# Two four-branch attention layers, then an FFN, mixer and FFN block

A Trainium2 kernel in raw Bass, and a series of changes to it. Each change is traced through the code, then its result is given.

The kernel keeps the residual `XT` in SBUF and runs two attention layers, an FFN, a mixer of eight turns, and a second FFN. The sync engine loads weight panels into two `RAW` slots, and GpSimd writes them into `WP`. The scalar engine writes operands into `XP[:, 0]`, and the vector engine's `low` writes `XP[:, 1]`; in this version both index the same float32 bytes, as do the two members of each `parts` pair, and `product` is one float32 matmul. The tensor engine accumulates into four PSUM pairs `PP`, which the scalar and vector engines empty. Explicit semaphores order everything: `panel_loaded` and `panel_split` for panels, `hi_done` and `x_split` for operands, `tile_ready` and `tile_taken` for PSUM, and a step counter such as `pool_step` behind each `chained` call.

## The inputs

The reference program's inputs, by name, type and shape:

~~~text
x: float32 [1, 1024, 1024]
mem: float32 [1, 256, 1024]
positions: int32 [1, 1024]
w_in: float32 [2, 1024, 2912]
rel_bias: float32 [2, 4, 257]
mla_q_norm: float32 [2, 192]
w_uq: float32 [2, 192, 384]
mla_kv_norm: float32 [2, 128]
w_ukv: float32 [2, 128, 512]
swa_sinks: float32 [2, 4]
w_mem_kv: float32 [2, 1024, 512]
w_out: float32 [2, 1024, 1024]
ln_gain: float32 [2, 1024]
ln_bias: float32 [2, 1024]
norm_ffn1_2: float32 [1, 1024]
w_ffn1_gu_2: float32 [1, 1024, 5632]
w_ffn1_down_2: float32 [1, 2816, 1024]
norm_mix_2: float32 [1, 1024]
w_in_2: float32 [1, 1024, 7168]
conv_w_2: float32 [1, 4, 1024]
conv_b_2: float32 [1, 1024]
lru_w_gates_2: float32 [1, 2, 2, 16, 64, 64]
lru_b_gates_2: float32 [1, 2, 2, 1024]
lru_lambda_2: float32 [1, 2, 1024]
q_norm_2: float32 [1, 64]
k_norm_2: float32 [1, 64]
rel_pos_bias_2: float32 [1, 16, 15, 31]
w_out_2: float32 [1, 1024, 1024]
norm_ffn2_2: float32 [1, 1024]
w_ffn2_gu_2: float32 [1, 1024, 5632]
w_ffn2_down_2: float32 [1, 2816, 1024]
~~~

## The kernel

This version passes the check below. Parts that the changes do not touch are left out, as marked.

~~~python
from contextlib import ExitStack
import numpy as np
import concourse.bass as bass
from concourse import mybir
F32 = mybir.dt.float32
I32 = mybir.dt.int32
PART = mybir.dt.float32
ACT = mybir.ActivationFunctionType
ALU = mybir.AluOpType
AX = mybir.AxisListType
P = 128
D = 1024
T = 1024
KT = D // P
TT = T // P
HALF = 512
LAYERS = 2
NEG = -1e30
ALPHA = (2.0 * LAYERS) ** 0.25
HD = 64
MLA_SCALE = 96 ** -0.5
Q_RANK = 192
D_FF = 2816
FT = D_FF // P
FF_GROUPS = ((0, 8), (8, 8), (16, 6))
LRU_C = 8.0
ARENA = 29184
REL_KEYS = 640
GRID = 64
NA_M = 16
NA_INNER = 9
LAYER_PANELS = (
# ... lines 33 to 38 left out
NPANEL_LAYER = len(LAYER_PANELS)
PANEL_COLS = {"un0": 256, "un1": 256, "ur": 256, "uk0": 128, "uk1": 128, "uv0": 128, "uv1": 128}
NPANEL_FFN = 2 * FT + 8 * len(FF_GROUPS)
MIX_PANELS = ["xr", "gr", "ga", "q", "k", "v", "gb", "gates"]
L_COLS = {"ln_g": (0, 8), "ln_b": (8, 8), "qn0": (16, 1), "qn1": (17, 1), "kvn": (18, 1), "sink": (19, 4)}
NL_COLS = 23
S_COLS = {"n1": (0, 8), "nm": (8, 8), "n2": (16, 8), "qn": (24, 1), "kn": (25, 1)}
NS_COLS = 26
NM_COLS = 11
# ... lines 48 to 80 left out
def mixer_rows(qb):
    r = 2 * qb
    first = min(max(r - 4, 0), 8)
    last = min(max(r + 1 - 4, 0), 8) + 7
    return first, last - first + 1
LAYER_UNITS, LAYER_CHUNKS = make_units(layer_specs())
# ... lines 87 to 106 left out
MIX_UNITS, MIX_CHUNKS = mixer_units()
LAYER_TILES = (
# ... lines 109 to 115 left out
MIX_TILES = ["xr", "gr", "ga", "q", "k", "ss_q", "ss_k", "v", "gb", "gate0", "gate1", "gate2", "gate3"]
TILE_SECTIONS = [("layers", LAYERS, len(LAYER_TILES)), ("rms1", 1, 1), ("gu1", FT // 2, 4), ("down1", 2, 4),
                 ("rmsm", 1, 1), ("mix", 8, len(MIX_TILES)), ("out", 1, 8),
                 ("rms2", 1, 1), ("gu2", FT // 2, 4), ("down2", 2, 4)]
PANEL_SECTIONS = [("layers", LAYERS, NPANEL_LAYER), ("gu1", FT // 2, 4), ("down1", 2, 12),
                  ("mix", 8, 8), ("out", 1, 8), ("gu2", FT // 2, 4), ("down2", 2, 12)]
def tile_bases():
    base, table = [0] * 4, {}
    for name, turns, n in TILE_SECTIONS:
        per = [len(range(s, n, 4)) for s in range(4)]
        table[name] = (list(base), per)
        base = [b + turns * p for b, p in zip(base, per)]
    return table
def panel_bases():
    base, table = 0, {}
    for name, turns, n in PANEL_SECTIONS:
        table[name] = (base, n)
        base += turns * n
    return table
TILE_BASE, PANEL_BASE = tile_bases(), panel_bases()
def tiles_before(section, turn, t):
    base, per = TILE_BASE[section]
    return turn * per[t % 4] + (base[t % 4] + t // 4)
def panels_before(section, turn, n):
    base, per = PANEL_BASE[section]
    return turn * (per // 2) + (base // 2 + n // 2)
NUL, NUM = len(LAYER_UNITS), len(MIX_UNITS)
def build(nc, io):
    ctx = ExitStack()
    with ctx:
        def sb(name, shape, dt=F32):
            return ctx.enter_context(nc.sbuf_tensor(name, shape, dt))
        def sem(name):
            return ctx.enter_context(nc.semaphore(name))
        XT = sb("residual", [P, KT * T])
        XP_ = sb("operand", [P, KT * T], PART)
        XP = XP_[:, :].rearrange("p (o k) -> p o k", o=1).to_broadcast([P,2,KT*T])
        RAW = sb("panel_raw", [P, 2, 1024])
        WP_ = sb("panel_parts", [P, 2, 1024], PART)
        WP = WP_[:, :].rearrange("p s (o k) -> p s o k", o=1).to_broadcast([P,2,2,1024])
        STAT = sb("stats", [P, 2 * T])
        ARE = sb("arena", [P, ARENA])
        ident = sb("ident", [P, P])
        ones = sb("ones", [P, P])
        swap = sb("swap", [P, 2, P])
        O_sb = sb("o_norm", [P, 2, P])
        LC = sb("layer_cols", [P, NL_COLS])
        SC = sb("second_cols", [P, NS_COLS])
        MCA = sb("mix_cols_all", [P, 8, NM_COLS])
        DECA = sb("decay_all", [P, 8, 4])
        MC = sb("mix_cols", [P, NM_COLS])
        DEC = sb("decay", [P, 4])
        RC = sb("rope_cols", [P, 4])
        negsink = sb("negsink", [P, 4])
        NM = sb("neg_max", [P, 4])
        RS = sb("row_sum", [P, 4])
        ES = sb("sink_exp", [P, 4])
        RI = sb("row_inv", [P, 4])
        tiny = sb("tiny", [P, 64])
        zero = RC[:, 3:4]
        head_ones = sb("head_ones", [P, P])
        def arena(start, cols):
            assert start + cols <= ARENA, (start, cols)
            return ARE[:, start:start + cols]
        def parts(start, cols):
            v = arena(start, cols)
            return v, v
        G = arena(0, 8 * T)
        QK = arena(8192, 8 * T)
        V = arena(16384, 2048)
        PB = [arena(18432 + 1024 * s, 1024) for s in range(2)]
        PT = [arena(20480 + 1024 * s, 1024) for s in range(2)]
        BIAS = arena(22528, 4 * REL_KEYS)
        COS64, SIN64, COS32, SIN32 = (arena(25088 + 1024 * n, 1024) for n in range(4))
        KVN = parts(22528, T)
        SQ_Q = [QK[:, 7 * T:8 * T], QK[:, 6 * T:7 * T]]
        SQ_KV = PT[1]
        QN = (STAT[:, :], STAT[:, :])
        MEMRAW = QK[:, 4 * T:6 * T]
        MEMP = parts(8192 + 6 * T, 2 * T)
        AP_ = parts(0, FT * T)
        SIL = [arena(22528 + 1024 * s, 1024) for s in range(2)]
        AF = [arena(24576 + 1024 * s, 1024) for s in range(2)]
        SQ = [arena(26624 + 1024 * s, 1024) for s in range(2)]
        YP = parts(0, KT * T)
        QM, KM, GB = (arena(8192 + 1024 * n, 1024) for n in range(3))
        VM = arena(11264, 1024)
        BE = arena(12288, 2 * NA_M * GRID)
        BI = arena(14336, 2 * NA_INNER * GRID)
        PBM = [arena(15488 + 640 * s, 640) for s in range(2)]
        PTM = [arena(16768 + 640 * s, 640) for s in range(2)]
        CMASK = arena(18048, GRID)
        XR = arena(18112, 1032)
        XC = arena(19144, 1024)
        XCP = parts(20168, 1024)
        TMP_M = arena(20168, 1024)
        RF, IF, RB, IB, GR, SGA, AD = (arena(21192 + 1024 * n, 1024) for n in range(7))
        PP = [ctx.enter_context(nc.psum_tensor(f"pair{n}", [P, 1024], F32)) for n in range(4)]
        PTB = [PP[2][:, 0:512], PP[2][:, 512:1024]]
        OB = [PP[3][:, 0:512], PP[3][:, 512:1024]]
# ... lines 216 to 252 left out
        act_split = sem("act_split")
        dve_waited = sem("dve_waited")
        pe_waited = sem("pe_waited")
        dve_step = sem("dve_step")
# ... lines 257 to 281 left out
        def tview(base, k):
            return base[:, k * T:(k + 1) * T]
        def geometry(u):
            if u.branch == "n":
                nk = u.nr * GRID
            else:
                nk = len(u.kts) * P
            return nk, [min(P, nk - P * j) for j in range(len(u.kts))]
# ... lines 290 to 317 left out
        def pbuf(u):
            return (PBM if u.branch == "n" else PB)[u.n % 2]
        def ptbuf(u):
            return (PTM if u.branch == "n" else PT)[u.n % 2]
        def gate_of(u):
            cols = slice(u.qb * P, (u.qb + 1) * P)
            if u.branch == "n":
                return GB[:, cols]
            return tview(G, {"a": 0, "b": 2, "c": 4, "m": 6}[u.branch] + u.pair)[:, cols]
# ... lines 327 to 350 left out
            def count(self, n):
                return self.ub + n
            def pair_count(self, v):
                return self.vb + v
            def chunk_count(self, bank, n):
                return self.cb[bank] + n
            def last_chunk(self, n):
                u = self.units[n - self.first]
                bank, use, _, _ = u.chunks[-1]
                return bank, self.chunk_count(bank, use + 1)
        def branch_units(b):
            return [u for u in LAYER_UNITS if u.branch == b]
        @block.sync
        def _(sp):
            def panel(section, turn, n, src, cols=1024):
                s = n % 2
                sp.wait_ge(panel_split[s], panels_before(section, turn, n))
                sp.dma_start(RAW[:, s, 0:cols], src).then_inc(panel_loaded[s], 16)
            for dst, name in ((ident, "ident"), (ones, "ones"), (swap, "swap"), (SC, "scols"),
                              (MCA, "mcols"), (RC, "rope_cols"), (head_ones, "head_ones")):
                sp.dma_start(dst[:], io[name]).then_inc(const_loaded, 16)
            sp.dma_start(STAT[:, 0:T].bitcast(I32), io["positions"].to_broadcast([P, T])).then_inc(const_loaded, 16)
            for k in range(KT):
                sp.dma_start(tview(XT, k), io["xT"][:, k, :]).then_inc(x_loaded, 16)
            with sp.Fori(0, LAYERS) as l:
                for n in range(4):
                    panel("layers", l, n, io["wl"][l, n])
                sp.wait_ge(x_split, l * 16 + 8)
                sp.dma_start(BIAS.rearrange("p (h k) -> p h k", h=4), io["rel"][l]).then_inc(bias_loaded, 16)
                sp.dma_start(LC[:], io["lcols"][l]).then_inc(cols_loaded, 16)
                sp.dma_start(MEMRAW.rearrange("p (k m) -> p k m", k=KT), io["memT"]).then_inc(mem_loaded, 16)
                for n in range(4, NPANEL_LAYER):
                    c = PANEL_COLS.get(LAYER_PANELS[n], 1024)
                    panel("layers", l, n, io["wl"][l, n][:, 0:c], c)
            def ffn(idx):
                with sp.Fori(0, FT // 2) as i:
                    for j in range(4):
                        panel(f"gu{idx}", i, j, io[f"wgu{idx}"][i, j])
                with sp.Fori(0, 2) as i:
                    for j in range(12):
                        c = FF_GROUPS[j % 3][1] * P
                        panel(f"down{idx}", i, j, io[f"wdn{idx}"][i, j][:, 0:c], c)
            ffn(1)
            sp.wait_ge(tile_taken[3], tiles_before("down1", 2, 3))
            sp.dma_start(CMASK, io["cmask"]).then_inc(const_loaded, 16)
            with sp.Fori(0, 8) as i:
                sp.wait_ge(max_ready, LAYERS * NUL + i * NUM)
# ... lines 398 to 410 left out
        def _(pool):
            steps = [0]
            def chained(ins):
                steps[0] += 1
                ins.then_inc(pool_step, 1)
                pool.wait_ge(pool_step, steps[0])
            def restart():
                pool.sem_clear(pool_step)
                steps[0] = 0
            def panel(section, turn, n, cols, used):
                s = n % 2
                pool.wait_ge(panel_loaded[s], (panels_before(section, turn, n) + 1) * 16)
                if used is not None:
                    pool.wait_ge(*used)
                chained(nc.gpsimd.tensor_tensor(WP[:, s, 0, 0:cols], RAW[:, s, 0:cols],
                                                zero.to_broadcast([P, cols]), ALU.add))
                nc.gpsimd.tensor_tensor(WP[:, s, 1, 0:cols], RAW[:, s, 0:cols], zero.to_broadcast([P, cols]),
                                        ALU.add).then_inc(panel_split[s], 1)
            def tile_done(section, turn, t):
                return tile_ready[t % 4], tiles_before(section, turn, t) + 1
            def turn_before(section, turn, t):
                base, per = TILE_BASE[section]
                assert t // 4 + 1 == per[t % 4]
                return tile_ready[t % 4], turn * per[t % 4] + base[t % 4]
            pool.wait_ge(const_loaded, 16 * 8)
            with pool.Fori(0, LAYERS) as l:
                restart()
                for n, name in enumerate(LAYER_PANELS):
                    if n >= 2:
                        used = tile_done("layers", l, layer_t[LAYER_PANELS[n - 2]])
                    else:
                        used = turn_before("layers", l, layer_t[LAYER_PANELS[n - 2]])
                    panel("layers", l, n, PANEL_COLS.get(name, 1024), used)
                    if name == "ag1":
                        pool.wait_ge(mem_loaded, l * 16 + 16)
                        chained(nc.gpsimd.tensor_tensor(MEMP[0], MEMRAW, zero.to_broadcast([P, 2 * T]), ALU.add))
                        nc.gpsimd.tensor_tensor(MEMP[1], MEMRAW, zero.to_broadcast([P, 2 * T]), ALU.add).then_inc(mem_split, 1)
            def ffn(idx):
                with pool.Fori(0, FT // 2) as i:
                    restart()
                    for j in range(4):
                        if j >= 2:
                            used = tile_done(f"gu{idx}", i, j - 2)
                        else:
                            used = turn_before(f"gu{idx}", i, j + 2)
                        panel(f"gu{idx}", i, j, 1024, used)
                for t in (2, 3):
                    pool.wait_ge(tile_ready[t], tiles_before(f"gu{idx}", FT // 2, t))
                with pool.Fori(0, 2) as i:
                    restart()
                    for j in range(12):
                        o = j - 2
                        before = (idx - 1) * 16 + 8 * i
                        if o < 0:
                            used = ((down_used, before) if o % 3 != 2
                                    else turn_before(f"down{idx}", i, 3))
                        elif o % 3 == 2:
                            used = tile_done(f"down{idx}", i, o // 3)
                        else:
                            used = (down_used, before + 2 * (o // 3) + o % 3 + 1)
                        panel(f"down{idx}", i, j, FF_GROUPS[j % 3][1] * P, used)
# ... lines 472 to 475 left out
            with pool.Fori(0, 8) as i:
                restart()
                names = MIX_PANELS
                for j in range(8):
# ... lines 480 to 486 left out
                    if j == 2:
                        pool.wait_ge(mix_bias_loaded, i * 16 + 16)
                        pool.wait_ge(const_loaded, 16 * 9)
                        pool.wait_ge(max_ready, LAYERS * NUL + i * NUM)
                        for h in range(2):
# ... lines 492 to 509 left out
        @block.tensor
        def _(pe):
            def acquire(section, turn, t):
                pe.wait_ge(tile_taken[t % 4], tiles_before(section, turn, t))
                return PP[t % 4]
            def weights(section, turn, n):
                pe.wait_ge(panel_split[n % 2], panels_before(section, turn, n) + 1)
                return WP[:, n % 2, 0], WP[:, n % 2, 1]
            def product(out, stat, mov, first, last):
                return nc.tensor.matmul(out, stat[0], mov[0], start=first, stop=last)
            def pick(pair, rows, cols):
                return pair[0][rows, cols], pair[1][rows, cols]
            ALL = slice(0, P)
            def across(dst, w, mov, nk, ready=None, width=T, w0=0, rows=None):
                for c in range(0, width, HALF):
                    n = min(HALF, width - c)
                    for k in range(nk):
                        if ready is not None and c == 0:
                            pe.wait_ge(x_split, ready + (k + 1))
                        r = ALL if rows is None else rows[k]
                        last = product(dst[:, c:c + n], pick(w, r, slice(w0 + k * P, w0 + (k + 1) * P)),
                                       pick(mov, r, slice(k * width + c, k * width + c + n)), k == 0, k == nk - 1)
                return last
            def down(dst, w, mov, nk, tokens=TT, width=T):
                for tt in range(tokens):
                    for k in range(nk):
                        last = product(dst[:, tt * P:(tt + 1) * P],
                                       pick(mov, ALL, slice(k * width + tt * P, k * width + (tt + 1) * P)),
                                       pick(w, ALL, slice(k * P, (k + 1) * P)), k == 0, k == nk - 1)
                return last
            def plain(dst, stat, mov, k0=0, k1=P, first=True, last=True):
                for c in (0, HALF):
                    m = nc.tensor.matmul(dst[:, c:c + HALF], stat[k0:k1], mov[k0:k1, c:c + HALF], start=first, stop=last)
                return m
            xp = (XP[:, 0], XP[:, 1])
            def attention(units, turn, mixer=False):
                a = Attention(units, turn, mixer)
                n0, n1 = units[0].n, units[-1].n + 1
# ... lines 548 to 557 left out
                def transposes(n):
# ... lines 559 to 561 left out
                    for bank, use, c0, nc_ in u.chunks:
                        pe.wait_ge(pt_taken[bank], a.chunk_count(bank, use))
                        if rows[c0] < P:
                            pe.sem_inc(pe_waited, 1)
                        for j in range(nc_):
                            r = rows[c0 + j]
# ... lines 568 to 584 left out
                def outputs(v):
                    pe.wait_ge(o_normed, a.pair_count(v + 1))
                    nc.tensor.transpose(OB[v % 2][:, P:2 * P], O_sb[:, v % 2], ident[:]).then_inc(ot_ready, 1)
                scores(n0)
                scores(n0 + 1)
# ... lines 590 to 598 left out
            def all_gated(a_count):
                pe.wait_ge(gated, a_count)
            pe.wait_ge(const_loaded, 16 * 8)
            with pe.Fori(0, LAYERS) as l:
                pn = [0]
                def tile(name):
                    return acquire("layers", l, layer_t[name])
                def done(m, name):
                    m.then_inc(tile_ready[layer_t[name] % 4], 1)
                def wpanel():
                    pn[0] += 1
                    return weights("layers", l, pn[0] - 1)
                def taken(name):
                    t = layer_t[name]
                    pe.wait_ge(tile_taken[t % 4], tiles_before("layers", l, t) + 1)
                def ends(last):
                    t1 = layer_t[last]
                    for t in range(max(0, t1 - 3), t1 + 1):
                        taken(LAYER_TILES[t])
# ... lines 618 to 638 left out
                for name in ("mq0", "mq1", "mg0", "mg1"):
                    dst, w = tile(name), wpanel()
                    done(across(dst, w, xp, KT), name)
                pe.wait_ge(mem_split, l + 1)
                for name in ("mk0", "mk1"):
                    dst, w = tile(name), wpanel()
# ... lines 645 to 691 left out
            def rms(section, n):
                dst = acquire(section, 0, 0)
                pe.wait_ge(sums_ready, S0 + n + 1)
                plain(dst, ones, STAT[:, 0:T]).then_inc(tile_ready[0], 1)
            def ffn(idx, xbase):
                with pe.Fori(0, FT // 2) as i:
                    for j in range(4):
                        dst = acquire(f"gu{idx}", i, j)
                        w = weights(f"gu{idx}", i, j)
                        across(dst, w, xp, KT, ready=xbase if j == 0 else None).then_inc(tile_ready[j], 1)
                pe.wait_ge(act_split, FT * idx)
                with pe.Fori(0, 2) as i:
                    for j in range(4):
                        dst = acquire(f"down{idx}", i, j)
                        for g, (k0, nk) in enumerate(FF_GROUPS):
                            w = weights(f"down{idx}", i, 3 * j + g)
                            for c in (0, HALF):
                                for k in range(nk):
                                    m = product(dst[:, c:c + HALF], pick(w, ALL, slice(k * P, (k + 1) * P)),
                                                pick(AP_, ALL, slice((k0 + k) * T + c, (k0 + k) * T + c + HALF)),
                                                g == 0 and k == 0, g == 2 and k == nk - 1)
                            m.then_inc(tile_ready[j] if g == 2 else down_used, 1)
# ... lines 714 to 716 left out
            with pe.Fori(0, 8) as i:
                pn2 = [0]
                def mtile(name):
                    return acquire("mix", i, mix_t[name])
                def mdone(m, name):
                    m.then_inc(tile_ready[mix_t[name] % 4], 1)
                def mpanel():
                    pn2[0] += 1
                    return weights("mix", i, pn2[0] - 1)
                pe.wait_ge(gated, i * (NUM // 2) + LAYERS * NUL // 2)
                for name in ("xr", "gr", "ga", "q", "k"):
                    dst, w = mtile(name), mpanel()
                    mdone(across(dst, w, xp, KT, ready=X0 + 8 if name == "xr" else None), name)
                for n, name in enumerate(("ss_q", "ss_k")):
                    dst = mtile(name)
                    pe.wait_ge(mix_sq, 2 * i + n + 1)
                    for c in (0, HALF):
                        m = nc.tensor.matmul(dst[:, c:c + HALF], head_ones[:], (RF, IF)[n][:, c:c + HALF], start=True, stop=True)
                    mdone(m, name)
                dst, w = mtile("v"), mpanel()
                mdone(down(dst, w, xp, KT), "v")
                dst, w = mtile("gb"), mpanel()
                mdone(across(dst, w, xp, KT), "gb")
                w = mpanel()
                for g in range(4):
                    dst = mtile(f"gate{g}")
                    pe.wait_ge(conv_split, i + 1)
# ... lines 744 to 757 left out
        def _(act):
            steps = [0]
            def chained(ins):
                steps[0] += 1
                ins.then_inc(act_step, 1)
                act.wait_ge(act_step, steps[0])
            def restart():
                act.sem_clear(act_step)
                steps[0] = 0
            def copy(dst, src, scale=1.0):
                return nc.scalar.activation(dst, src, ACT.Copy, scale=scale)
            def ready(section, turn, t):
                act.wait_ge(tile_ready[t % 4], tiles_before(section, turn, t) + 1)
                return PP[t % 4]
            def inverse_root(v, y, section, turn, t):
                act.wait_ge(tile_taken[t % 4], tiles_before(section, turn, t) + 1)
                chained(nc.scalar.activation(y, v, ACT.Ln))
                nc.scalar.activation(y, y, ACT.Exp, scale=-0.5).then_inc(guess, 1)
            def attention(units, turn, mixer=False):
                a = Attention(units, turn, mixer)
                n0, n1 = units[0].n, units[-1].n + 1
# ... lines 779 to 802 left out
                                    act.wait_ge(values_ready, a.count(u.n - 1))
                                r = rows[c0]
                                copy(ptbuf(u)[0:r, c0 * P:(c0 + nc_) * P], PTB[0][0:r, 0:nc_ * P]).then_inc(pt_taken[0], 1)
            for k in range(KT):
                act.wait_ge(x_loaded, 16 * KT)
                copy(XP[:, 0, k * T:(k + 1) * T], tview(XT, k)).then_inc(hi_done, 1)
            for n, (cos, sin) in enumerate(((COS64, SIN64), (COS32, SIN32))):
                act.wait_ge(rope_arg, n + 1)
                chained(nc.scalar.activation(cos, sin, ACT.Abs))
                act.wait_ge(const_loaded, 16 * 8)
                chained(nc.scalar.activation(cos, cos, ACT.Sin, scale=-1.0, bias=RC[:, 2:3]))
                nc.scalar.activation(sin, sin, ACT.Sin).then_inc(rope_tab, 1)
            with act.Fori(0, LAYERS) as l:
                restart()
                def take(name):
                    return ready("layers", l, layer_t[name])
                def freed(ins, name):
                    ins.then_inc(tile_taken[layer_t[name] % 4], 1)
                def v_tile(name, c0, width, tokens=TT):
                    src = take(name)[:, 0:tokens * P].rearrange("p (t c) -> p t c", c=P)
                    dst = V[:, 0:tokens * 256].rearrange("p (t c) -> p t c", c=256)[:, :, c0:c0 + P]
                    freed(copy(dst, src), name)
                def gate_tile(name, g):
                    freed(nc.scalar.activation(tview(G, g), take(name)[:, :], ACT.Silu), name)
# ... lines 827 to 865 left out
                for n, (dst, src, r) in enumerate(((QN[0][:, 0:T], PB[0], P), (QN[0][:, T:2 * T], PB[1], 64), (KVN[0], PT[0], P))):
                    act.wait_ge(normed_b, l * 3 + n + 1)
                    copy(dst[0:r], src[0:r]).then_inc(b_hi, 1)
                act.wait_ge(b_split, l * 3 + 3)
                for n in range(2):
# ... lines 871 to 882 left out
                for k in range(KT):
                    copy(XP[:, 0, k * T:(k + 1) * T], tview(G, k)).then_inc(hi_done, 1)
                for k in range(KT):
                    act.wait_ge(centered, l * 8 + k + 1)
# ... lines 887 to 890 left out
                for k in range(KT):
                    act.wait_ge(scaled, l * 8 + k + 1)
                    chained(nc.scalar.activation(tview(XT, k), tview(XT, k), ACT.Identity,
                                                 scale=LC[:, k:k + 1], bias=LC[:, 8 + k:9 + k]))
                    copy(XP[:, 0, k * T:(k + 1) * T], tview(XT, k)).then_inc(hi_done, 1)
            def rms(section, n):
                for k in range(KT):
                    if k >= 2:
                        act.wait_ge(sq_used, 8 * LAYERS + 8 * n + k - 1)
                    nc.scalar.activation(SQ[k % 2], tview(XT, k), ACT.Square).then_inc(sq_ready, 1)
                inverse_root(SIL[0], SIL[1], section, 0, 0)
                for k in range(KT):
                    act.wait_ge(h_ready, 8 * n + k + 1)
                    copy(XP[:, 0, k * T:(k + 1) * T], SQ[k % 2]).then_inc(hi_done, 1)
            def ffn(idx):
                with act.Fori(0, FT // 2) as i:
                    for j in range(2):
                        nc.scalar.activation(SIL[j], ready(f"gu{idx}", i, 2 * j)[:, :], ACT.Silu).then_inc(tile_taken[2 * j], 1)
                        act.wait_ge(tile_taken[2 * j + 1], tiles_before(f"gu{idx}", i, 2 * j + 1) + 1)
                        copy(AP_[0][:, bass.ds((i * 2 + j) * T, T)], AF[j]).then_inc(act_hi, 1)
            rms("rms1", 0)
            ffn(1)
            for j in range(4):
                act.wait_ge(tile_taken[j], tiles_before("down1", 2, j))
            rms("rmsm", 1)
            e8 = tiny[:, 0:16].rearrange("p (m d) -> p m d", m=8)
            act.wait_ge(const_loaded, 16 * 9)
            chained(nc.scalar.activation(e8, MCA[:, :, 9:11], ACT.Abs))
            chained(nc.scalar.activation(e8, e8, ACT.Exp, scale=-1.0))
            nc.scalar.activation(e8, e8, ACT.Ln, bias=1.0).then_inc(decay_in, 1)
            with act.Fori(0, 8) as i:
                restart()
                def mtake(name):
                    return ready("mix", i, mix_t[name])
                def mfreed(ins, name):
                    ins.then_inc(tile_taken[mix_t[name] % 4], 1)
# ... lines 927 to 931 left out
                for n, name in enumerate(("q", "k")):
                    src = mtake(name)
                    copy((QM, KM)[n], src[:, :])
                    nc.scalar.activation((RF, IF)[n], src[:, :], ACT.Square).then_inc(mix_sq, 1)
                    act.wait_ge(mix_sq, 2 * i + n + 1)
                    chained(copy(tiny[:, 16:17], NM[:, 0:1]) if False else nc.scalar.activation(tiny[:, 16:17], RC[:, 2:3], ACT.Copy))
# ... lines 938 to 955 left out
                act.wait_ge(y_ready, i + 1)
                copy(YP[0][:, bass.ds(i * T, T)], RF).then_inc(y_hi, 1)
            for t in range(8):
                act.wait_ge(tile_taken[t % 4], tiles_before("out", 0, t) + 1)
# ... lines 960 to 962 left out
        def _(dve):
            steps = [0]
            V_ = nc.vector
            def chained(ins):
                steps[0] += 1
                ins.then_inc(dve_step, 1)
                dve.wait_ge(dve_step, steps[0])
            def restart():
                dve.sem_clear(dve_step)
                steps[0] = 0
            def tt(out, a, b, op):
                return V_.tensor_tensor(out, a, b, op)
            def stt(out, a, s, b, op0, op1):
                return V_.scalar_tensor_tensor(out=out, in0=a, scalar=s, in1=b, op0=op0, op1=op1)
            def ready(section, turn, t):
                dve.wait_ge(tile_ready[t % 4], tiles_before(section, turn, t) + 1)
                return PP[t % 4]
            def low(n_hi, dst, src, hi, sem_hi=None, sem_out=None):
                dve.wait_ge(hi_done if sem_hi is None else sem_hi, n_hi)
                tt(dst, src, hi, ALU.max).then_inc(x_split if sem_out is None else sem_out, 1)
            def variance(v, section, turn, t, n, eps):
                V_.tensor_scalar(v, ready(section, turn, t)[:, :], 1.0 / n, eps, ALU.mult, ALU.add)\
                  .then_inc(tile_taken[t % 4], 1)
            def refine(v, y, tmp, n_guess):
                dve.wait_ge(guess, n_guess)
                chained(tt(tmp, y, y, ALU.mult))
                chained(stt(tmp, tmp, -0.5, v, ALU.mult, ALU.mult))
                chained(stt(y, tmp, 1.5, y, ALU.add, ALU.mult))
            def attention(units, turn, mixer=False):
                a = Attention(units, turn, mixer)
                n0, n1 = units[0].n, units[-1].n + 1
                def row_max(n):
                    u = units[n - n0]
                    nk, _ = geometry(u)
                    dve.wait_ge(scores_ready, a.count(n + 1))
                    S = PP[n % 2]
                    nm = NM[:, n % 4:n % 4 + 1]
                    bias = bias_of(u)
                    if bias is not None:
                        if n >= n0 + 2:
                            bank, cnt = a.last_chunk(n - 2)
                            dve.wait_ge(pt_full[bank], cnt)
                        dve.sem_inc(dve_waited, 1)
                        V_.tensor_tensor_reduce(out=pbuf(u)[:, 0:nk], in0=S[:, 0:nk], in1=bias, scale=-1.0, scalar=3e38,
                                                op0=ALU.add, op1=ALU.min, accum_out=nm).then_inc(max_ready, 1)
                        return
                    masks = []
                    if u.branch == "b" or (u.branch == "c"):
                        masks.append((slice(0, 64), slice(nk - 64, nk)))
                    if u.branch == "c" and u.qb > 0:
                        masks.append((slice(64, 128), slice(0, 64)))
                    for r, c in masks:
# ... lines 1015 to 1033 left out
                def normalise(v):
# ... lines 1035 to 1040 left out
                    tt(O_sb[:, v % 2].rearrange("p (h d) -> p h d", h=2),
                       OB[v % 2][:, 0:P].rearrange("p (h d) -> p h d", h=2),
                       RI[:, s:s + 2].rearrange("p (h o) -> p h o", o=1).to_broadcast([P, 2, HD]), ALU.mult).then_inc(o_normed, 1)
                def gate(v):
                    u = units[2 * v - n0]
                    dve.wait_ge(ot_ready, a.pair_count(v + 1))
                    tt(gate_of(u), OB[v % 2][:, P:2 * P], gate_of(u), ALU.mult).then_inc(gated, 1)
                for n in range(n0, n1 + 4):
# ... lines 1049 to 1054 left out
                    if (n - n0) % 2 == 0 and n - 4 >= n0 and n - 3 < n1:
                        gate((n - 4) // 2)
            dve.wait_ge(const_loaded, 16 * 8)
            pos = STAT[:, T:2 * T]
            k_, r_ = PB[0], PB[1]
            chained(V_.tensor_copy(pos, STAT[:, 0:T].bitcast(I32)))
            MAGIC = 1.5 * 2.0 ** 23
# ... lines 1062 to 1064 left out
            PI = float(np.nextafter(np.float32(np.pi), np.float32(0)))
            for n, sin in enumerate((SIN64, SIN32)):
# ... lines 1067 to 1069 left out
                for c in (C1, C2, C3):
                    chained(stt(r_, k_, -c, r_, ALU.mult, ALU.add))
                V_.tensor_scalar(sin, r_, PI, -PI, ALU.min, ALU.max).then_inc(rope_arg, 1)
                dve.wait_ge(rope_arg, n + 1)
            dve.wait_ge(rope_tab, 2)
            for k in range(KT):
                low(k + 1, XP[:, 1, k * T:(k + 1) * T], tview(XT, k), XP[:, 0, k * T:(k + 1) * T])
            with dve.Fori(0, LAYERS) as l:
                restart()
                def take(name):
                    return ready("layers", l, layer_t[name])
                def slot_sem(name):
                    return tile_taken[layer_t[name] % 4]
                def rotate(q, name, cos, sin, rows=slice(0, P)):
                    tmp = PB[1] if name == "swap_q" else PT[1]
                    tt(tmp[rows], take(name)[rows, :], sin[rows], ALU.mult).then_inc(slot_sem(name), 1)
                    chained(tt(q[rows], q[rows], cos[rows], ALU.mult))
                    dve.wait_ge(slot_sem(name), tiles_before("layers", l, layer_t[name]) + 1)
                    return tt(q[rows], q[rows], tmp[rows], ALU.add)
# ... lines 1089 to 1132 left out
                for k in range(KT):
                    name = f"o{k}"
                    stt(tview(XT, k), tview(XT, k), ALPHA, take(name)[:, :], ALU.mult, ALU.add).then_inc(slot_sem(name), 1)
                    dve.wait_ge(slot_sem(name), tiles_before("layers", l, layer_t[name]) + 1)
                    if k == 1:
# ... lines 1138 to 1140 left out
                    elif k == KT - 1:
                        tt(acc, acc, tview(XT, k), ALU.add).then_inc(sums_ready, 1)
                V_.tensor_scalar(mean, take("mean")[:, :], 1.0 / D, None, ALU.mult).then_inc(slot_sem("mean"), 1)
                dve.wait_ge(slot_sem("mean"), tiles_before("layers", l, layer_t["mean"]) + 1)
                for k in range(KT):
                    tt(tview(XT, k), tview(XT, k), mean, ALU.subtract).then_inc(centered, 1)
                for k in range(KT):
# ... lines 1148 to 1150 left out
                    else:
                        dve.wait_ge(sq_used, l * 8 + k)
                        tt(acc, acc, PB[k % 2], ALU.add).then_inc(sq_used, 1)
                dve.wait_ge(sq_used, l * 8 + 8)
                V_.tensor_copy(tiny[:, 32:33], RC[:, 0:1]).then_inc(sums_ready, 1)
# ... lines 1156 to 1162 left out
            def rms(section, n, gains):
                acc = STAT[:, 0:T]
                for k in range(KT):
                    dve.wait_ge(sq_ready, 8 * LAYERS + 8 * n + k + 1)
                    if k == 0:
                        V_.tensor_copy(acc, SQ[0]).then_inc(sq_used, 1)
                    else:
                        dve.wait_ge(sq_used, 8 * LAYERS + 8 * n + k)
                        tt(acc, acc, SQ[k % 2], ALU.add).then_inc(sq_used, 1)
                dve.wait_ge(sq_used, 8 * LAYERS + 8 * n + 8)
                V_.tensor_copy(tiny[:, 32:33], RC[:, 0:1]).then_inc(sums_ready, 1)
                variance(SIL[0], section, 0, 0, D, 1e-6)
                refine(SIL[0], SIL[1], AF[0], 3 * LAYERS + n + 1 + (16 if n == 2 else 0))
                for k in range(KT + 1):
                    if k < KT:
                        if k >= 2:
                            dve.wait_ge(x_split, H0 + 8 * n + k - 1)
                        g = SC[:, gains + k:gains + k + 1]
                        stt(SQ[k % 2], tview(XT, k), g, SIL[1], ALU.mult, ALU.mult).then_inc(h_ready, 1)
                    if k >= 1:
                        dve.wait_ge(h_ready, 8 * n + k)
                        low(H0 + 8 * n + k, XP[:, 1, (k - 1) * T:k * T], SQ[(k - 1) % 2], XP[:, 0, (k - 1) * T:k * T])
            def ffn(idx):
                with dve.Fori(0, FT // 2) as i:
                    for j in range(2):
                        u = ready(f"gu{idx}", i, 2 * j + 1)
                        dve.wait_ge(tile_taken[2 * j], tiles_before(f"gu{idx}", i, 2 * j) + 1)
                        tt(AF[j], u[:, :], SIL[j], ALU.mult).then_inc(tile_taken[2 * j + 1], 1)
                        dve.wait_ge(tile_taken[2 * j + 1], tiles_before(f"gu{idx}", i, 2 * j + 1) + 1)
                        dve.wait_ge(act_hi, (idx - 1) * FT + 2 * i + j + 1)
                        f = bass.ds((i * 2 + j) * T, T)
                        tt(AP_[1][:, f], AF[j], AP_[0][:, f], ALU.max).then_inc(act_split, 1)
                with dve.Fori(0, 2) as i:
                    for j in range(4):
                        x = XT[:, bass.ds((i * 4 + j) * T, T)]
                        stt(x, ready(f"down{idx}", i, j)[:, :], 0.5, x, ALU.mult, ALU.add).then_inc(tile_taken[j], 1)
            rms("rms1", 0, 0)
            ffn(1)
            rms("rmsm", 1, 8)
            chained(V_.tensor_scalar(SC[:, 24:25], SC[:, 24:25], HD ** -0.5, None, ALU.mult))
            dve.wait_ge(decay_in, 1)
# ... lines 1204 to 1212 left out
            with dve.Fori(0, 8) as i:
                restart()
                def mtaken(name):
                    t = mix_t[name]
                    dve.wait_ge(tile_taken[t % 4], tiles_before("mix", i, t) + 1)
# ... lines 1218 to 1237 left out
                for d, (r, g) in enumerate(((RF, IF), (RB, IB))):
                    chained(tt(g, g, XC, ALU.mult))
                    dve.wait_ge(lru_a, 2 * i + d + 1)
                    chained(tt(TMP_M, AD, AD, ALU.mult))
                    stt(TMP_M, TMP_M, 1.0, r, ALU.add, ALU.mult).then_inc(lru_u, 1)
                    dve.wait_ge(lru_s, 2 * i + d + 1)
                    chained(tt(g, g, r, ALU.mult))
                    o, a_, b_ = (r, AD, g) if d == 0 else (r[:, ::-1], AD[:, ::-1], g[:, ::-1])
                    V_.tensor_tensor_scan(out=o, data0=a_, data1=b_, initial=0.0, op0=ALU.mult, op1=ALU.add).then_inc(lru_scanned, 1)
                    dve.wait_ge(lru_scanned, 2 * i + d + 1)
                chained(tt(RF, RF, RB, ALU.add))
                chained(tt(RF, RF, GR, ALU.mult))
                chained(tt(RF, RF, SGA, ALU.mult))
                tt(RF, RF, GB, ALU.add).then_inc(y_ready, 1)
                dve.wait_ge(y_ready, i + 1)
                yc = bass.ds(i * T, T)
                low(i + 1, YP[1][:, yc], RF, YP[0][:, yc], y_hi, y_split)
            for n in range(8):
                x = tview(XT, n)
                tt(x, ready("out", 0, n)[:, :], x, ALU.add).then_inc(tile_taken[n % 4], 1)
            rms("rms2", 2, 16)
            ffn(2)
    return nc
def panels_of(w):
    k, m = w.shape[0] // P, w.shape[1] // P
    return w.reshape(k, P, m, P).transpose(2, 1, 0, 3).reshape(m, P, k * P)
def pad_to(a, cols):
    return np.pad(a, [(0, 0)] * (a.ndim - 1) + [(0, cols - a.shape[-1])])
def columns(v):
    return v.reshape(-1, P).T
# ... lines 1268 to 1283 left out
def ffn_panels(w_gu, w_down):
    g, u = panels_of(w_gu[:, :D_FF]), panels_of(w_gu[:, D_FF:])
    gu = np.stack([g, u], axis=1).reshape(FT // 2, 4, P, 1024)
    down = [np.stack([pad_to(panels_of(w_down[k0 * P:(k0 + nk) * P]), 1024) for k0, nk in FF_GROUPS], axis=1)]
    return gu, down[0].reshape(2, 12, P, 1024)
def gate_panels(w):
    out = np.zeros((8, P, 4, P), w.dtype)
    for b in range(2):
        h = slice(HD * b, HD * b + HD)
        out[:, h, :, h] = w.reshape(4, 8, 2, HD, HD)[:, :, b].transpose(1, 2, 0, 3)
    return out.reshape(8, P, 512)
def rel_tables(rel_bias):
    d = np.arange(P)[:, None] + 512 - np.arange(REL_KEYS)[None, :]
    return rel_bias[:, :, np.clip(d, -128, 128) + 128].transpose(0, 2, 1, 3)
def grid_tables(rpb):
    par, qc = np.arange(P) // GRID, np.arange(P) % GRID
    dr = np.clip(np.arange(NA_M)[None, :] - par[:, None], 0, 14)
    dc = np.clip(np.arange(GRID)[None, :] - qc[:, None], -15, 15) + 15
    t = rpb[:, dr[:, :, None], dc[:, None, :]]
    return t.reshape(8, 2, P, NA_M * GRID).transpose(0, 2, 1, 3)
# ... lines 1304 to 1319 left out
def kernel(**inputs):
# ... lines 1321 to 1334 left out
    arrays["scols"] = np.concatenate([
        columns(a["norm_ffn1_2"][0]), columns(a["norm_mix_2"][0]), columns(a["norm_ffn2_2"][0]),
        np.tile(a["q_norm_2"][0], 2)[:, None], np.tile(a["k_norm_2"][0], 2)[:, None]], axis=1)
# ... lines 1338 to 1350 left out
    for name, v in arrays.items():
        feed["in_" + name] = np.ascontiguousarray(v)
        io[name] = nc.dram_tensor("in_" + name, v.shape, mybir.dt.from_np(v.dtype), kind="ExternalInput").ap()
    io["out"] = nc.dram_tensor("out_xT", (2, 4, P, T), F32, kind="ExternalOutput").ap()
# ... lines 1355 to 1358 left out
~~~

## The check

Each version is built for the chip and then run in the instruction-level simulator with its race detector on. The run must end, and the outputs must be finite and agree with the reference within bounds. A version can fail by a data race (a PSUM bank conflict among them), a semaphore race, a deadlock, NaN or inf, wrong values, a read of memory that it has not written, or a refusal by the build. The simulator fills memory that was never written with NaN and refuses most reads of bytes that still belong to an earlier tile.

## Change 1, to the kernel above

~~~diff
--- before.py
+++ after.py
@@ -4,7 +4,7 @@
 from concourse import mybir
 F32 = mybir.dt.float32
 I32 = mybir.dt.int32
-PART = mybir.dt.float32
+PART = mybir.dt.bfloat16
 ACT = mybir.ActivationFunctionType
 ALU = mybir.AluOpType
 AX = mybir.AxisListType
@@ -148,11 +148,9 @@
         def sem(name):
             return ctx.enter_context(nc.semaphore(name))
         XT = sb("residual", [P, KT * T])
-        XP_ = sb("operand", [P, KT * T], PART)
-        XP = XP_[:, :].rearrange("p (o k) -> p o k", o=1).to_broadcast([P,2,KT*T])
+        XP = sb("operand", [P, 2, KT * T], PART)
         RAW = sb("panel_raw", [P, 2, 1024])
-        WP_ = sb("panel_parts", [P, 2, 1024], PART)
-        WP = WP_[:, :].rearrange("p s (o k) -> p s o k", o=1).to_broadcast([P,2,2,1024])
+        WP = sb("panel_parts", [P, 2, 2, 1024], PART)
         STAT = sb("stats", [P, 2 * T])
         ARE = sb("arena", [P, ARENA])
         ident = sb("ident", [P, P])
@@ -178,8 +176,8 @@
             assert start + cols <= ARENA, (start, cols)
             return ARE[:, start:start + cols]
         def parts(start, cols):
-            v = arena(start, cols)
-            return v, v
+            v = arena(start, cols).bitcast(PART)
+            return v[:, 0:cols], v[:, cols:2 * cols]
         G = arena(0, 8 * T)
         QK = arena(8192, 8 * T)
         V = arena(16384, 2048)
@@ -190,7 +188,7 @@
         KVN = parts(22528, T)
         SQ_Q = [QK[:, 7 * T:8 * T], QK[:, 6 * T:7 * T]]
         SQ_KV = PT[1]
-        QN = (STAT[:, :], STAT[:, :])
+        QN = (STAT[:, :].bitcast(PART)[:, 0:2 * T], STAT[:, :].bitcast(PART)[:, 2 * T:4 * T])
         MEMRAW = QK[:, 4 * T:6 * T]
         MEMP = parts(8192 + 6 * T, 2 * T)
         AP_ = parts(0, FT * T)
@@ -424,8 +422,8 @@
                     pool.wait_ge(*used)
                 chained(nc.gpsimd.tensor_tensor(WP[:, s, 0, 0:cols], RAW[:, s, 0:cols],
                                                 zero.to_broadcast([P, cols]), ALU.add))
-                nc.gpsimd.tensor_tensor(WP[:, s, 1, 0:cols], RAW[:, s, 0:cols], zero.to_broadcast([P, cols]),
-                                        ALU.add).then_inc(panel_split[s], 1)
+                nc.gpsimd.tensor_tensor(WP[:, s, 1, 0:cols], RAW[:, s, 0:cols], WP[:, s, 0, 0:cols],
+                                        ALU.subtract).then_inc(panel_split[s], 1)
             def tile_done(section, turn, t):
                 return tile_ready[t % 4], tiles_before(section, turn, t) + 1
             def turn_before(section, turn, t):
@@ -516,7 +514,9 @@
                 pe.wait_ge(panel_split[n % 2], panels_before(section, turn, n) + 1)
                 return WP[:, n % 2, 0], WP[:, n % 2, 1]
             def product(out, stat, mov, first, last):
-                return nc.tensor.matmul(out, stat[0], mov[0], start=first, stop=last)
+                nc.tensor.matmul(out, stat[0], mov[0], start=first, stop=False)
+                nc.tensor.matmul(out, stat[0], mov[1], start=False, stop=False)
+                return nc.tensor.matmul(out, stat[1], mov[0], start=False, stop=last)
             def pick(pair, rows, cols):
                 return pair[0][rows, cols], pair[1][rows, cols]
             ALL = slice(0, P)
@@ -979,7 +979,7 @@
                 return PP[t % 4]
             def low(n_hi, dst, src, hi, sem_hi=None, sem_out=None):
                 dve.wait_ge(hi_done if sem_hi is None else sem_hi, n_hi)
-                tt(dst, src, hi, ALU.max).then_inc(x_split if sem_out is None else sem_out, 1)
+                tt(dst, src, hi, ALU.subtract).then_inc(x_split if sem_out is None else sem_out, 1)
             def variance(v, section, turn, t, n, eps):
                 V_.tensor_scalar(v, ready(section, turn, t)[:, :], 1.0 / n, eps, ALU.mult, ALU.add)\
                   .then_inc(tile_taken[t % 4], 1)
@@ -1191,7 +1191,7 @@
                         dve.wait_ge(tile_taken[2 * j + 1], tiles_before(f"gu{idx}", i, 2 * j + 1) + 1)
                         dve.wait_ge(act_hi, (idx - 1) * FT + 2 * i + j + 1)
                         f = bass.ds((i * 2 + j) * T, T)
-                        tt(AP_[1][:, f], AF[j], AP_[0][:, f], ALU.max).then_inc(act_split, 1)
+                        tt(AP_[1][:, f], AF[j], AP_[0][:, f], ALU.subtract).then_inc(act_split, 1)
                 with dve.Fori(0, 2) as i:
                     for j in range(4):
                         x = XT[:, bass.ds((i * 4 + j) * T, T)]
~~~

The change makes `PART` bfloat16, gives `XP`, `WP`, `QN` and the `parts` buffers separate high and low halves, writes most low halves by subtraction, and makes `product` three accumulating matmuls. Two things are to be checked: whether `XP` and `WP` hold disjoint halves whose writes are ordered before the matmuls read them, and whether `MEMP[1]` holds the remainder of `MEMRAW` after `MEMP[0]` that `product` adds in.

`XP` is now one tensor `[P, 2, KT * T]`, so `XP[:, 0]` and `XP[:, 1]` lie 8192 bfloat16 elements apart. The scalar engine's `copy` fills a block of the first and increments `hi_done`; `low` waits for that count, subtracts into the second and increments `x_split`; `across` waits for `ready + (k + 1)`. In `panel` the first `WP` write is `chained` on `pool_step`, and the second subtracts and increments `panel_split[s]`, for which `weights` waits. Both pairs are disjoint and complete before they are read.

`MEMP[0]` is `MEMRAW` plus `zero`, rounded to bfloat16. The line for `MEMP[1]` is untouched: it too adds `zero`, then increments `mem_split`. `parts` now returns separate halves of 2048 elements, so both hold the same rounded memory M.

`product` adds all three terms: W0·M + W0·M + W1·M, about 2·W·M. `pe.wait_ge(mem_split, l + 1)` stands directly before `mk0` and `mk1`, so those memory projections come out doubled in both layers, and the attention logits built on them are far from correct.

Verdict: it gives wrong values.

Result: the version gave wrong values.

~~~text
output 0 (1, 1024, 1024): relative error 1.314e+00 (under 2e-2 is asked for); farthest at (0, 217, 472): -586.8784790039062 for 806.7119750976562
~~~

## Change 2, to the kernel above

~~~diff
--- before.py
+++ after.py
@@ -4,7 +4,7 @@
 from concourse import mybir
 F32 = mybir.dt.float32
 I32 = mybir.dt.int32
-PART = mybir.dt.float32
+PART = mybir.dt.bfloat16
 ACT = mybir.ActivationFunctionType
 ALU = mybir.AluOpType
 AX = mybir.AxisListType
@@ -148,11 +148,9 @@
         def sem(name):
             return ctx.enter_context(nc.semaphore(name))
         XT = sb("residual", [P, KT * T])
-        XP_ = sb("operand", [P, KT * T], PART)
-        XP = XP_[:, :].rearrange("p (o k) -> p o k", o=1).to_broadcast([P,2,KT*T])
+        XP = sb("operand", [P, 2, KT * T], PART)
         RAW = sb("panel_raw", [P, 2, 1024])
-        WP_ = sb("panel_parts", [P, 2, 1024], PART)
-        WP = WP_[:, :].rearrange("p s (o k) -> p s o k", o=1).to_broadcast([P,2,2,1024])
+        WP = sb("panel_parts", [P, 2, 2, 1024], PART)
         STAT = sb("stats", [P, 2 * T])
         ARE = sb("arena", [P, ARENA])
         ident = sb("ident", [P, P])
@@ -178,8 +176,8 @@
             assert start + cols <= ARENA, (start, cols)
             return ARE[:, start:start + cols]
         def parts(start, cols):
-            v = arena(start, cols)
-            return v, v
+            v = arena(start, cols).bitcast(PART)
+            return v[:, 0:cols], v[:, cols:2 * cols]
         G = arena(0, 8 * T)
         QK = arena(8192, 8 * T)
         V = arena(16384, 2048)
@@ -190,7 +188,7 @@
         KVN = parts(22528, T)
         SQ_Q = [QK[:, 7 * T:8 * T], QK[:, 6 * T:7 * T]]
         SQ_KV = PT[1]
-        QN = (STAT[:, :], STAT[:, :])
+        QN = (STAT[:, :].bitcast(PART)[:, 0:2 * T], STAT[:, :].bitcast(PART)[:, 2 * T:4 * T])
         MEMRAW = QK[:, 4 * T:6 * T]
         MEMP = parts(8192 + 6 * T, 2 * T)
         AP_ = parts(0, FT * T)
@@ -444,7 +442,7 @@
                     if name == "ag1":
                         pool.wait_ge(mem_loaded, l * 16 + 16)
                         chained(nc.gpsimd.tensor_tensor(MEMP[0], MEMRAW, zero.to_broadcast([P, 2 * T]), ALU.add))
-                        nc.gpsimd.tensor_tensor(MEMP[1], MEMRAW, zero.to_broadcast([P, 2 * T]), ALU.add).then_inc(mem_split, 1)
+                        nc.gpsimd.tensor_tensor(MEMP[1], MEMRAW, MEMP[0], ALU.subtract).then_inc(mem_split, 1)
             def ffn(idx):
                 with pool.Fori(0, FT // 2) as i:
                     restart()
@@ -516,7 +514,9 @@
                 pe.wait_ge(panel_split[n % 2], panels_before(section, turn, n) + 1)
                 return WP[:, n % 2, 0], WP[:, n % 2, 1]
             def product(out, stat, mov, first, last):
-                return nc.tensor.matmul(out, stat[0], mov[0], start=first, stop=last)
+                nc.tensor.matmul(out, stat[0], mov[0], start=first, stop=False)
+                nc.tensor.matmul(out, stat[0], mov[1], start=False, stop=False)
+                return nc.tensor.matmul(out, stat[1], mov[0], start=False, stop=last)
             def pick(pair, rows, cols):
                 return pair[0][rows, cols], pair[1][rows, cols]
             ALL = slice(0, P)
@@ -979,7 +979,7 @@
                 return PP[t % 4]
             def low(n_hi, dst, src, hi, sem_hi=None, sem_out=None):
                 dve.wait_ge(hi_done if sem_hi is None else sem_hi, n_hi)
-                tt(dst, src, hi, ALU.max).then_inc(x_split if sem_out is None else sem_out, 1)
+                tt(dst, src, hi, ALU.subtract).then_inc(x_split if sem_out is None else sem_out, 1)
             def variance(v, section, turn, t, n, eps):
                 V_.tensor_scalar(v, ready(section, turn, t)[:, :], 1.0 / n, eps, ALU.mult, ALU.add)\
                   .then_inc(tile_taken[t % 4], 1)
@@ -1191,7 +1191,7 @@
                         dve.wait_ge(tile_taken[2 * j + 1], tiles_before(f"gu{idx}", i, 2 * j + 1) + 1)
                         dve.wait_ge(act_hi, (idx - 1) * FT + 2 * i + j + 1)
                         f = bass.ds((i * 2 + j) * T, T)
-                        tt(AP_[1][:, f], AF[j], AP_[0][:, f], ALU.max).then_inc(act_split, 1)
+                        tt(AP_[1][:, f], AF[j], AP_[0][:, f], ALU.subtract).then_inc(act_split, 1)
                 with dve.Fori(0, 2) as i:
                     for j in range(4):
                         x = XT[:, bass.ds((i * 4 + j) * T, T)]
~~~

The change makes `PART` bfloat16, separates high and low halves in `XP`, `WP`, `QN` and the `parts` buffers, writes low halves including `MEMP[1]` by subtraction, and makes `product` three accumulating matmuls. Two things are to be checked: whether `WP[:, s, 1]`, as `panel` writes it, holds the remainder that the third matmul expects, and whether `MEMP[0]` has landed before the subtraction into `MEMP[1]` reads it.

`panel` writes `WP[:, s, 0, 0:cols]` as `RAW` plus `zero`, and then writes `WP[:, s, 1, 0:cols]` as `RAW` plus `zero` again. `WP` is now `[P, 2, 2, 1024]`, so these are two separate bfloat16 buffers that hold the same rounded weight W. The third matmul, `stat[1], mov[0]`, needs the weight's remainder there. With x = x0 + x1, `across` gets W·x0 + W·x1 + W·x0, which is about 2·W·x.

In an FFN the gate and up tiles are both doubled. For positive g, silu(2g) exceeds 2·silu(g), so `AF` grows more than fourfold. The down panels pass through the same `panel` and double it again, so such terms enter `XT` at more than eight times their size.

`MEMP[0]` is written through `chained`, which increments `pool_step` on completion and waits for that count before the subtraction into `MEMP[1]` is issued. The GPSIMD page of the Trainium skill asks for such a wait where a Pool instruction reads partitions that a different core wrote; here each core reads its own, and the wait holds the two instructions in order as well. That pair is right, but every panel's low half is a second full weight, so the outputs are wrong.

Verdict: it gives wrong values.

Result: the version gave wrong values.

~~~text
output 0 (1, 1024, 1024): relative error 8.003e+00 (under 2e-2 is asked for); farthest at (0, 720, 455): 9182.021484375 for 107.04752349853516
~~~

## Change 3, to the kernel above

~~~diff
--- before.py
+++ after.py
@@ -4,7 +4,7 @@
 from concourse import mybir
 F32 = mybir.dt.float32
 I32 = mybir.dt.int32
-PART = mybir.dt.float32
+PART = mybir.dt.bfloat16
 ACT = mybir.ActivationFunctionType
 ALU = mybir.AluOpType
 AX = mybir.AxisListType
@@ -148,11 +148,9 @@
         def sem(name):
             return ctx.enter_context(nc.semaphore(name))
         XT = sb("residual", [P, KT * T])
-        XP_ = sb("operand", [P, KT * T], PART)
-        XP = XP_[:, :].rearrange("p (o k) -> p o k", o=1).to_broadcast([P,2,KT*T])
+        XP = sb("operand", [P, 2, KT * T], PART)
         RAW = sb("panel_raw", [P, 2, 1024])
-        WP_ = sb("panel_parts", [P, 2, 1024], PART)
-        WP = WP_[:, :].rearrange("p s (o k) -> p s o k", o=1).to_broadcast([P,2,2,1024])
+        WP = sb("panel_parts", [P, 2, 2, 1024], PART)
         STAT = sb("stats", [P, 2 * T])
         ARE = sb("arena", [P, ARENA])
         ident = sb("ident", [P, P])
@@ -178,8 +176,8 @@
             assert start + cols <= ARENA, (start, cols)
             return ARE[:, start:start + cols]
         def parts(start, cols):
-            v = arena(start, cols)
-            return v, v
+            v = arena(start, cols).bitcast(PART)
+            return v[:, 0:cols], v[:, cols:2 * cols]
         G = arena(0, 8 * T)
         QK = arena(8192, 8 * T)
         V = arena(16384, 2048)
@@ -190,7 +188,7 @@
         KVN = parts(22528, T)
         SQ_Q = [QK[:, 7 * T:8 * T], QK[:, 6 * T:7 * T]]
         SQ_KV = PT[1]
-        QN = (STAT[:, :], STAT[:, :])
+        QN = (STAT[:, :].bitcast(PART)[:, 0:2 * T], STAT[:, :].bitcast(PART)[:, 2 * T:4 * T])
         MEMRAW = QK[:, 4 * T:6 * T]
         MEMP = parts(8192 + 6 * T, 2 * T)
         AP_ = parts(0, FT * T)
@@ -424,8 +422,8 @@
                     pool.wait_ge(*used)
                 chained(nc.gpsimd.tensor_tensor(WP[:, s, 0, 0:cols], RAW[:, s, 0:cols],
                                                 zero.to_broadcast([P, cols]), ALU.add))
-                nc.gpsimd.tensor_tensor(WP[:, s, 1, 0:cols], RAW[:, s, 0:cols], zero.to_broadcast([P, cols]),
-                                        ALU.add).then_inc(panel_split[s], 1)
+                nc.gpsimd.tensor_tensor(WP[:, s, 1, 0:cols], RAW[:, s, 0:cols], WP[:, s, 0, 0:cols],
+                                        ALU.subtract).then_inc(panel_split[s], 1)
             def tile_done(section, turn, t):
                 return tile_ready[t % 4], tiles_before(section, turn, t) + 1
             def turn_before(section, turn, t):
@@ -444,7 +442,7 @@
                     if name == "ag1":
                         pool.wait_ge(mem_loaded, l * 16 + 16)
                         chained(nc.gpsimd.tensor_tensor(MEMP[0], MEMRAW, zero.to_broadcast([P, 2 * T]), ALU.add))
-                        nc.gpsimd.tensor_tensor(MEMP[1], MEMRAW, zero.to_broadcast([P, 2 * T]), ALU.add).then_inc(mem_split, 1)
+                        nc.gpsimd.tensor_tensor(MEMP[1], MEMRAW, MEMP[0], ALU.subtract).then_inc(mem_split, 1)
             def ffn(idx):
                 with pool.Fori(0, FT // 2) as i:
                     restart()
@@ -516,7 +514,9 @@
                 pe.wait_ge(panel_split[n % 2], panels_before(section, turn, n) + 1)
                 return WP[:, n % 2, 0], WP[:, n % 2, 1]
             def product(out, stat, mov, first, last):
-                return nc.tensor.matmul(out, stat[0], mov[0], start=first, stop=last)
+                nc.tensor.matmul(out, stat[0], mov[0], start=first, stop=False)
+                nc.tensor.matmul(out, stat[0], mov[1], start=False, stop=False)
+                return nc.tensor.matmul(out, stat[1], mov[0], start=False, stop=last)
             def pick(pair, rows, cols):
                 return pair[0][rows, cols], pair[1][rows, cols]
             ALL = slice(0, P)
@@ -809,7 +809,7 @@
             for n, (cos, sin) in enumerate(((COS64, SIN64), (COS32, SIN32))):
                 act.wait_ge(rope_arg, n + 1)
                 chained(nc.scalar.activation(cos, sin, ACT.Abs))
-                act.wait_ge(const_loaded, 16 * 8)
+                act.wait_ge(const_loaded, 16 * 7)
                 chained(nc.scalar.activation(cos, cos, ACT.Sin, scale=-1.0, bias=RC[:, 2:3]))
                 nc.scalar.activation(sin, sin, ACT.Sin).then_inc(rope_tab, 1)
             with act.Fori(0, LAYERS) as l:
@@ -914,7 +914,7 @@
                 act.wait_ge(tile_taken[j], tiles_before("down1", 2, j))
             rms("rmsm", 1)
             e8 = tiny[:, 0:16].rearrange("p (m d) -> p m d", m=8)
-            act.wait_ge(const_loaded, 16 * 9)
+            act.wait_ge(const_loaded, 16 * 8)
             chained(nc.scalar.activation(e8, MCA[:, :, 9:11], ACT.Abs))
             chained(nc.scalar.activation(e8, e8, ACT.Exp, scale=-1.0))
             nc.scalar.activation(e8, e8, ACT.Ln, bias=1.0).then_inc(decay_in, 1)
@@ -979,7 +979,7 @@
                 return PP[t % 4]
             def low(n_hi, dst, src, hi, sem_hi=None, sem_out=None):
                 dve.wait_ge(hi_done if sem_hi is None else sem_hi, n_hi)
-                tt(dst, src, hi, ALU.max).then_inc(x_split if sem_out is None else sem_out, 1)
+                tt(dst, src, hi, ALU.subtract).then_inc(x_split if sem_out is None else sem_out, 1)
             def variance(v, section, turn, t, n, eps):
                 V_.tensor_scalar(v, ready(section, turn, t)[:, :], 1.0 / n, eps, ALU.mult, ALU.add)\
                   .then_inc(tile_taken[t % 4], 1)
@@ -1002,7 +1002,6 @@
                         if n >= n0 + 2:
                             bank, cnt = a.last_chunk(n - 2)
                             dve.wait_ge(pt_full[bank], cnt)
-                        dve.sem_inc(dve_waited, 1)
                         V_.tensor_tensor_reduce(out=pbuf(u)[:, 0:nk], in0=S[:, 0:nk], in1=bias, scale=-1.0, scalar=3e38,
                                                 op0=ALU.add, op1=ALU.min, accum_out=nm).then_inc(max_ready, 1)
                         return
@@ -1191,7 +1190,7 @@
                         dve.wait_ge(tile_taken[2 * j + 1], tiles_before(f"gu{idx}", i, 2 * j + 1) + 1)
                         dve.wait_ge(act_hi, (idx - 1) * FT + 2 * i + j + 1)
                         f = bass.ds((i * 2 + j) * T, T)
-                        tt(AP_[1][:, f], AF[j], AP_[0][:, f], ALU.max).then_inc(act_split, 1)
+                        tt(AP_[1][:, f], AF[j], AP_[0][:, f], ALU.subtract).then_inc(act_split, 1)
                 with dve.Fori(0, 2) as i:
                     for j in range(4):
                         x = XT[:, bass.ds((i * 4 + j) * T, T)]
~~~

The change splits operands into bfloat16 high and low halves multiplied by three matmuls, lowers two of the scalar engine's `const_loaded` waits by 16, and drops the `dve_waited` increment in `row_max`. Two things are to be checked: whether `RC` and `MCA` have landed, by whatever chain of waits, before `activation` reads them, and whether every low half that `product` reads holds the remainder of its high half.

The sync engine issues seven constant loads and then `positions`, each adding 16, so `const_loaded` reaches 128 when all eight have landed; `CMASK` later takes it to 144. The vector engine passes `dve.wait_ge(const_loaded, 16 * 8)` before the instruction that increments `rope_arg`, and the scalar engine waits for `rope_arg` before its lowered wait of 112. All 128 are counted by then, so 112 cannot pass on a partial set, and `RC` and `MCA` are in place. The later wait of 128 stands directly before a read of `MCA`; `pool` still waits for 144.

`low` subtracts `XP[:, 0]` or `YP[0]` after its `hi_done` or `y_hi` count. `AP_[1]` subtracts after `act_hi`; `WP[:, s, 1]` and `MEMP[1]` subtract after a `chained` high half. The low halves of `QN`, `KVN` and `XCP` are written in lines left out, which the change does not touch. `product` then sums W0·x0 + W0·x1 + W1·x0 with `start=first` on the first matmul alone. The missing W1·x1 is below 2^-14 of the product.

In `row_max`, the wait on `scores_ready` and, from the third unit on, the wait on `pt_full[bank]` still precede the reduction, so the dropped increment exposes no operand; no printed line waits for `dve_waited`.

Verdict: it passes the check.

Result: the version passed the check.

## Change 4, on top of change 3

~~~diff
--- before.py
+++ after.py
@@ -4,7 +4,7 @@
 from concourse import mybir
 F32 = mybir.dt.float32
 I32 = mybir.dt.int32
-PART = mybir.dt.bfloat16
+PART = mybir.dt.float16
 ACT = mybir.ActivationFunctionType
 ALU = mybir.AluOpType
 AX = mybir.AxisListType
@@ -809,7 +809,7 @@
             for n, (cos, sin) in enumerate(((COS64, SIN64), (COS32, SIN32))):
                 act.wait_ge(rope_arg, n + 1)
                 chained(nc.scalar.activation(cos, sin, ACT.Abs))
-                act.wait_ge(const_loaded, 16 * 7)
+                act.wait_ge(const_loaded, 16 * 8)
                 chained(nc.scalar.activation(cos, cos, ACT.Sin, scale=-1.0, bias=RC[:, 2:3]))
                 nc.scalar.activation(sin, sin, ACT.Sin).then_inc(rope_tab, 1)
             with act.Fori(0, LAYERS) as l:
@@ -914,7 +914,7 @@
                 act.wait_ge(tile_taken[j], tiles_before("down1", 2, j))
             rms("rmsm", 1)
             e8 = tiny[:, 0:16].rearrange("p (m d) -> p m d", m=8)
-            act.wait_ge(const_loaded, 16 * 8)
+            act.wait_ge(const_loaded, 16 * 9)
             chained(nc.scalar.activation(e8, MCA[:, :, 9:11], ACT.Abs))
             chained(nc.scalar.activation(e8, e8, ACT.Exp, scale=-1.0))
             nc.scalar.activation(e8, e8, ACT.Ln, bias=1.0).then_inc(decay_in, 1)
@@ -979,7 +979,7 @@
                 return PP[t % 4]
             def low(n_hi, dst, src, hi, sem_hi=None, sem_out=None):
                 dve.wait_ge(hi_done if sem_hi is None else sem_hi, n_hi)
-                tt(dst, src, hi, ALU.subtract).then_inc(x_split if sem_out is None else sem_out, 1)
+                tt(dst, src, hi, ALU.max).then_inc(x_split if sem_out is None else sem_out, 1)
             def variance(v, section, turn, t, n, eps):
                 V_.tensor_scalar(v, ready(section, turn, t)[:, :], 1.0 / n, eps, ALU.mult, ALU.add)\
                   .then_inc(tile_taken[t % 4], 1)
@@ -1002,6 +1002,7 @@
                         if n >= n0 + 2:
                             bank, cnt = a.last_chunk(n - 2)
                             dve.wait_ge(pt_full[bank], cnt)
+                        dve.sem_inc(dve_waited, 1)
                         V_.tensor_tensor_reduce(out=pbuf(u)[:, 0:nk], in0=S[:, 0:nk], in1=bias, scale=-1.0, scalar=3e38,
                                                 op0=ALU.add, op1=ALU.min, accum_out=nm).then_inc(max_ready, 1)
                         return
~~~

The change makes `PART` float16, raises two `const_loaded` waits by 16, restores the `dve_waited` increment, and has `low` write its result with `ALU.max` in place of `ALU.subtract`. Two things are to be checked: whether what `low` writes to `XP[:, 1]` and `YP[1]` is the term that the three matmuls in `product` need, and whether every value stored as `PART` stays within float16 range.

`low` waits for the high half and then runs `tt(dst, src, hi, ALU.max)`. Here `hi` is `src` rounded to float16, so the larger of the two, once the store rounds it to float16, equals `hi`. `XP` is `[P, 2, KT * T]`, so `XP[:, 1]` is a separate buffer, and it now holds a second copy of the operand instead of the remainder. `YP[1]` gets the same through `y_hi` and `y_split`.

`product` still adds three matmuls. With x1 equal to x0 to float16 precision, `across` accumulates W0·x0 + W0·x0 + W1·x0, about 2·W·x. `x_split` orders the matmuls after this write, so they read exactly these values. In `ffn` both gate and up are doubled, `AF` becomes silu(2g)·2u, and `down1` adds the result to `XT`. The `mix` panels that read `xp` are doubled too.

Float16 range does not enter into this: ordinary small values, stored without overflow, are already added twice. Every projection of `XP` departs by a factor near two, and the outputs are wrong.

Verdict: it gives wrong values.

Result: the version gave wrong values.

~~~text
output 0 (1, 1024, 1024): relative error 4.133e+00 (under 2e-2 is asked for); farthest at (0, 442, 319): 4288.6328125 for -341.7925109863281
~~~

## Change 5, on top of change 3

~~~diff
--- before.py
+++ after.py
@@ -730,8 +730,11 @@
                 for n, name in enumerate(("ss_q", "ss_k")):
                     dst = mtile(name)
                     pe.wait_ge(mix_sq, 2 * i + n + 1)
+                    pe.wait_ge(const_loaded, 32)
                     for c in (0, HALF):
-                        m = nc.tensor.matmul(dst[:, c:c + HALF], head_ones[:], (RF, IF)[n][:, c:c + HALF], start=True, stop=True)
+                        for h in range(2):
+                            r = slice(64 * h, 64 * h + 64)
+                            m = nc.tensor.matmul(dst[r, c:c + HALF], ones[r, r], (RF, IF)[n][r, c:c + HALF], start=True, stop=True)
                     mdone(m, name)
                 dst, w = mtile("v"), mpanel()
                 mdone(down(dst, w, xp, KT), "v")
@@ -1002,6 +1005,7 @@
                         if n >= n0 + 2:
                             bank, cnt = a.last_chunk(n - 2)
                             dve.wait_ge(pt_full[bank], cnt)
+                        dve.sem_inc(dve_waited, 1)
                         V_.tensor_tensor_reduce(out=pbuf(u)[:, 0:nk], in0=S[:, 0:nk], in1=bias, scale=-1.0, scalar=3e38,
                                                 op0=ALU.add, op1=ALU.min, accum_out=nm).then_inc(max_ready, 1)
                         return
~~~

The change computes `ss_q` and `ss_k` with two 64-row matmuls per column half, taking 64x64 blocks of `ones` instead of `head_ones`, adds a `const_loaded` wait, and restores the `dve_waited` increment. Two things are to be checked: whether the two matmuls write disjoint quadrants of `dst` so that neither `start=True` disturbs the other's sums, and whether `ones` is certain to have landed before the tensor engine reads it.

For h = 0 and 1, `r` is partitions 0-63 and 64-127, and it selects the rows of `ones`, of `RF` or `IF`, and of `dst`. The PSUM page of the Trainium skill says a first matmul clears its 2 KiB bank only on the 32-partition quadrants it writes: quadrants 0-1 for h = 0, quadrants 2-3 for h = 1. The collision it measured between writes of different row tiles is within one bank and quadrant, and these two matmuls share no quadrant. Each sum is also a single matmul with `start=True, stop=True`, so no partial sum is open. Each output row gets the sum of its own 64 squares, matching `HD = 64` and the gains tiled twice in `scols`. `mdone` signals only on the last of four matmuls, and by the TensorE page matmuls complete in program order.

`ones` is the second of eight loads that take `const_loaded` to 128. By itself 32 could be met by other loads, but the tensor engine passed `pe.wait_ge(const_loaded, 16 * 8)` before its layer loop, so `ones` has landed and the new wait is already met.

`mix_sq` still orders the squares, and `dve_waited` is a bare increment placed after the waits of `row_max`.

Verdict: it passes the check.

Result: the version passed the check.
